# A change to a kernel

A Trainium2 kernel in Tile for eight cores. Each change is traced through the code before it is run; then its result is given, and at the end why.

## The inputs

From the reference program:

~~~python
D_MODEL = 2048
BATCH = 1
SEQ = 256
DEPTH = 1
RET_QK_DIM = 128
RET_V_DIM = 256
RET_HEADS = D_MODEL // RET_V_DIM
RET_QK_WIDTH = RET_HEADS * RET_QK_DIM
RET_WIDTH = RET_HEADS * RET_V_DIM
CHUNK = 128
DIFF_HEAD_DIM = 128
DIFF_V_DIM = 2 * DIFF_HEAD_DIM
DIFF_HEADS = D_MODEL // DIFF_V_DIM
DIFF_QK_WIDTH = DIFF_HEADS * 2 * DIFF_HEAD_DIM
DIFF_WIDTH = DIFF_HEADS * DIFF_V_DIM
Q_BLOCK = 128
ROPE_THETA = 10000.0
NORM_EPS = 1e-6
SUBLN_EPS = 1e-5
SPLIT_SIZES = (RET_QK_WIDTH, RET_QK_WIDTH, RET_WIDTH, RET_WIDTH,
               DIFF_QK_WIDTH, DIFF_QK_WIDTH, DIFF_WIDTH, DIFF_WIDTH,
               D_MODEL, D_MODEL)
SPLIT_POINTS = tuple(int(v) for v in np.cumsum(SPLIT_SIZES)[:-1])
IN_WIDTH = int(sum(SPLIT_SIZES))
kernel_name = 'hybrid_retention_diffattn_gated_block'
_drawn_inputs = setup_float32
def setup_float32(seed: int = 0) -> dict:
    key = jax.random.key(0)
    ks = jax.random.split(key, 12)
    f32 = jnp.float32
    x = jax.random.normal(ks[0], (BATCH, SEQ, D_MODEL), f32)
    norm_w = 1.0 + 0.02 * jax.random.normal(ks[1], (DEPTH, D_MODEL), f32)
    w_in = jax.random.normal(ks[2], (DEPTH, D_MODEL, IN_WIDTH), f32) * D_MODEL ** -0.5
    w_ret_up = jax.random.normal(ks[3], (DEPTH, RET_WIDTH, D_MODEL), f32) * RET_WIDTH ** -0.5
    w_diff_up = jax.random.normal(ks[4], (DEPTH, DIFF_WIDTH, D_MODEL), f32) * DIFF_WIDTH ** -0.5
    w_out = jax.random.normal(ks[5], (DEPTH, D_MODEL, D_MODEL), f32) * D_MODEL ** -0.5
    lambda_q1 = 0.1 * jax.random.normal(ks[6], (DEPTH, DIFF_HEAD_DIM), f32)
    lambda_k1 = 0.1 * jax.random.normal(ks[7], (DEPTH, DIFF_HEAD_DIM), f32)
    lambda_q2 = 0.1 * jax.random.normal(ks[8], (DEPTH, DIFF_HEAD_DIM), f32)
    lambda_k2 = 0.1 * jax.random.normal(ks[9], (DEPTH, DIFF_HEAD_DIM), f32)
    subln_w = 1.0 + 0.02 * jax.random.normal(ks[10], (DEPTH, DIFF_V_DIM), f32)
    final_norm_w = 1.0 + 0.02 * jax.random.normal(ks[11], (D_MODEL,), f32)
    return {'x': x, 'norm_w': norm_w, 'w_in': w_in, 'w_ret_up': w_ret_up,
            'w_diff_up': w_diff_up, 'w_out': w_out, 'lambda_q1': lambda_q1,
            'lambda_k1': lambda_k1, 'lambda_q2': lambda_q2, 'lambda_k2': lambda_k2,
            'subln_w': subln_w, 'final_norm_w': final_norm_w}
def setup_float32(seed=0):
    import zlib
    import numpy as np
    out = dict(_drawn_inputs(seed))
    spreads = {}
    factors = {'norm_w': 3.48,
     'lambda_q1': 30.988,
     'lambda_q2': 4.15,
     'lambda_k2': 5.648,
     'subln_w': 22.432,
     'final_norm_w': 8.457,
     'lambda_k1': 2.671}
    for name, (base, spread) in spreads.items():
        noise = np.random.default_rng([zlib.crc32(name.encode()), seed]).standard_normal(out[name].shape)
        drawn = base * np.exp(spread * noise) if base else spread * noise
        out[name] = jnp.asarray(drawn.astype(out[name].dtype))
    for name, factor in factors.items():
        out[name] = (out[name] * factor).astype(out[name].dtype)
    return out
def setup_inputs():
    return {k: jnp.asarray(v).astype(jnp.bfloat16) for k, v in setup_float32(0).items()}
~~~

## The kernel

This version passes the check below.

~~~python
import math
import numpy as np
import concourse.bass as bass
import concourse.tile as tile
from concourse import masks, mybir
F32 = mybir.dt.float32
BF16 = mybir.dt.bfloat16
F16 = mybir.dt.float16
ALU = mybir.AluOpType
ACT = mybir.ActivationFunctionType
AX = mybir.AxisListType
D = 2048
S = 256
P = 128
KT = 16
R8 = ("core_a", "core_b", "hbm")
GROUPS = [list(range(8))]
def input_shard_spec():
    return {
        "w_ret_up": (None, None, R8),
        "w_diff_up": (None, None, R8),
        "w_out": (None, None, R8),
    }
def _tables():
    pos = np.arange(S, dtype=np.float64)
    ret_f = np.exp(-math.log(10000.0) * np.linspace(0.0, 1.0, 64))
    rope_f = 10000.0 ** (-np.arange(0, 128, 2) / 128.0)
    tabs = np.zeros((P, 4, S), np.float32)
    for i, f in enumerate((ret_f, rope_f)):
        ang = (pos[:, None] * f[None, :]).T
        tabs[:64, 2 * i] = np.cos(ang)
        tabs[64:, 2 * i] = np.cos(ang)
        tabs[:64, 2 * i + 1] = np.sin(ang)
        tabs[64:, 2 * i + 1] = -np.sin(ang)
    dec = np.zeros((8, P, 384), np.float32)
    k = np.arange(P)[:, None]
    j = np.arange(S)[None, :]
    for h in range(8):
        lg = np.log1p(-np.exp2(-5.0 - h))
        t = np.where(j >= k, np.exp(lg * np.maximum(j - k, 0)), 0.0)
        dec[h, :, :256] = t
        dec[h, :, 256:] = t[:, :128]
    return tabs.astype(np.float16), dec.astype(np.float16)
def kernel(tc: tile.TileContext, ins: dict, outs: list) -> None:
    nc = tc.nc
    with (
        tc.tile_pool(name="cst", bufs=1) as cst,
        tc.tile_pool(name="wts", bufs=1) as wts,
        tc.tile_pool(name="act", bufs=1) as act,
        tc.tile_pool(name="ps", bufs=8, space=bass.MemoryType.PSUM) as psp,
        tc.manual_schedule(),
    ):
        _body(tc, nc, ins, outs, cst, wts, act, psp)
def _body(tc, nc, ins, outs, cst, wts, act, psp):
    V, A, G, T, SY = nc.vector, nc.scalar, nc.gpsimd, nc.tensor, nc.sync
    tabs_np, dec_np = _tables()
    tabs_d = nc.inline_tensor(tabs_np, name="rot_tabs")
    dec_d = nc.inline_tensor(dec_np, name="decay_tab")
    x = ins["x"].rearrange("o (t p) d -> p (o t) d", p=P)
    w_in = ins["w_in"].rearrange("o (k p) n -> p (o k) n", p=P)
    out = outs[0].rearrange("o (t p) d -> p (o t) d", p=P)
    def bank(name, shape, dt=F32):
        return psp.tile(shape, dt, name=name, tag="bank")
    def f2k(name, shape):
        return act.tile(shape, F32, name=name, tag="f2k", bufs=6)
    zero = cst.tile([P, 512], BF16, name="zero")
    V.memset(zero[:], 0.0)
    ident = cst.tile([P, P], BF16, name="ident")
    masks.make_identity(nc, ident[:])
    xchunks = [(0, 2), (2, 4), (4, 6), (6, 8), (8, 12), (12, 16)]
    xs = {}
    def loadx(i, eng):
        a, b = xchunks[i]
        t = act.tile([P, 2, (b - a) * P], BF16, name=f"x{i}")
        eng.dma_start(out=t[:], in_=x[:, :, a * P:b * P])
        for k in range(a, b):
            xs[k] = (t, k - a)
    wqk, wv = {}, {}
    def view(off, n, stride):
        w = n * 8
        j0, dj = off // w, stride // w
        return w_in.rearrange("p k (j c) -> p k j c", c=w)[:, :, j0:j0 + dj + 1:dj, :]
    def dma2(eng, t, src):
        if t.shape[1] == 1:
            eng.dma_start(out=t[:], in_=src)
        else:
            for j in range(2):
                eng.dma_start(out=t[:, :, j, :], in_=src[:, :, j, :])
    def w1_parts(ks, pid, alloc=True):
        a, b = ks
        n = b - a
        h128, h256 = bass.ds(pid * 128, 128), bass.ds(pid * 256, 256)
        d = q = v = None
        if alloc:
            d = wts.tile([P, n, 2, 256], BF16, name=f"wd{a}")
            q = wts.tile([P, n, 2, 128], BF16, name=f"wq{a}")
            v = wts.tile([P, n, 2, 256], BF16, name=f"wv{a}")
            for i in range(n):
                wqk[a + i] = (d, q, i)
                wv[a + i] = (v, i)
        return (
            (d, view(6144, 256, 2048)[:, a:b, :, h256]),
            (q, view(0, 128, 1024)[:, a:b, :, h128]),
            (v, view(2048, 256, 8192)[:, a:b, :, h256]),
        )
    pid_a = A.partition_id()
    loadx(0, SY)
    loadx(1, SY)
    nw_raw = cst.tile([KT, P], BF16, name="nw_raw")
    SY.dma_start(out=nw_raw[:], in_=ins["norm_w"].rearrange("o (k p) -> (o k) p", p=P))
    pid = SY.partition_id()
    p0, p1 = w1_parts((0, 1), pid_a), w1_parts((1, 2), pid_a)
    q0, q1 = w1_parts((0, 1), pid, False), w1_parts((1, 2), pid, False)
    for i, (c, d) in enumerate(((p0, p1), (p0, p1), (q0, q1))):
        dma2(SY if i == 2 else A, p0[i][0], c[i][1])
        dma2(SY if i == 2 else A, p1[i][0], d[i][1])
    c2, c4, c8, c12 = (w1_parts(ks, pid) for ks in ((2, 4), (4, 8), (8, 12), (12, 16)))
    a2 = w1_parts((2, 4), pid_a, False)
    loadx(2, A)
    dma2(A, c2[0][0], a2[0][1])
    warm = cst.tile([P, 1], F32, name="warm")
    A.activation(warm[:], zero[:, 0:1], ACT.Exp)
    tabs = cst.tile([P, 4, S], F16, name="tabs")
    for i in (1, 2):
        dma2(SY, *c2[i])
    loadx(3, SY)
    dma2(SY, *c4[0])
    dma2(SY, *c4[2])
    loadx(4, SY)
    dma2(SY, *c4[1])
    dma2(SY, *c8[0])
    loadx(5, SY)
    dma2(SY, *c8[1])
    dma2(SY, *c8[2])
    SY.dma_start(out=tabs[:], in_=tabs_d[:, :, :])
    for i in range(3):
        dma2(SY, *c12[i])
    h256 = bass.ds(pid * 256, 256)
    wz, wg = {}, {}
    xres = cst.tile([P, 2, 256], BF16, name="xres")
    fw = cst.tile([P, 256], BF16, name="fw")
    lam_raw = cst.tile([4, P], BF16, name="lam_raw")
    dec = cst.tile([P, 384], F16, name="dec")
    subw = cst.tile([P, 256], BF16, name="subw")
    for dst, v, nm in ((wz, view(4096, 256, 8192), "wz"), (wg, view(14336, 256, 2048), "wg")):
        for a, n in ((0, 4), (4, 4), (8, 8)) if nm == "wz" else ((0, 8), (8, 8)):
            t = wts.tile([P, n, 2, 256], BF16, name=f"{nm}{a}")
            dma2(SY, t, v[:, a:a + n, :, h256])
            for i in range(n):
                dst[a + i] = (t, i)
            if nm == "wz" and a == 4:
                SY.dma_start(out=dec[:], in_=dec_d[bass.ds(pid, 1), :, :].rearrange("o p n -> p (o n)"))
                SY.dma_start(out=subw[:], in_=ins["subln_w"][0:1, :].broadcast_to([P, 256]))
            if nm == "wg" and a == 0:
                SY.dma_start(out=xres[:], in_=x[:, :, h256])
                SY.dma_start(out=fw[:], in_=ins["final_norm_w"][h256].unsqueeze(0).broadcast_to([P, 256]))
    wu = {}
    def load_up(nm, eng, halves=(0, 8)):
        if nm not in wu:
            wu[nm] = wts.tile([P, KT, 256], BF16, name=nm)
        src = ins[nm].rearrange("o (k p) n -> p (o k) n", p=P)
        for a in halves:
            eng.dma_start(out=wu[nm][:, a:a + 8, :], in_=src[:, a:a + 8, :])
    load_up("w_ret_up", SY)
    load_up("w_diff_up", SY, (0,))
    cmask = cst.tile([P, P], BF16, name="cmask")
    masks.make_causal_mask(nc, cmask[:], mask_val=-1e30)
    ones = cst.tile([P, P], F32, name="ones")
    G.memset(ones[:], 1.0)
    onesb = cst.tile([P, P], BF16, name="onesb")
    G.memset(onesb[:], 1.0)
    mhalf = cst.tile([P, 2], F32, name="mhalf")
    G.memset(mhalf[:], -0.5)
    epsf = cst.tile([P, 1], F32, name="epsf")
    G.memset(epsf[:], 1e-6)
    def rsqrt_cols(name, ss, inv_n, eps):
        m = cst.tile([P, 2], F32, name=name + "_m")
        G.tensor_scalar(m[:], ss[:], inv_n, eps, ALU.mult, ALU.add)
        r = cst.tile([P, 2], F32, name=name)
        G.tensor_tensor(r[:], m[:], mhalf[:], ALU.pow)
        return r
    p_dq = bank("p_dq", [P, 2, S])
    p_dk = bank("p_dk", [P, 2, S])
    p_rqk = bank("p_rqk", [P, 2, S])
    p_v = [bank(f"p_v{rt}", [P, 512]) for rt in range(2)]
    for i in range(4):
        pb = (p_dq, p_dk, p_rqk)[i % 3]
        T.matmul(pb[:].rearrange("p a s -> p (a s)"), zero[:, 0:P], zero[:], start=True, stop=i < 1)
    nwp = bank("nwp", [P, KT], BF16)
    nw = cst.tile([P, KT], F32, name="nw")
    ident2 = cst.tile([P, P], BF16, name="ident2")
    V.tensor_scalar(ident2[:], ident[:], 2.0, None, ALU.mult)
    xT = {}
    pt = {}
    ssp = cst.tile([P, 2, 6], F32, name="ssp")
    def squares(c):
        a, b = xchunks[c]
        for rt in range(2):
            junk = act.tile([P, 512], BF16, name="junk", bufs=2)
            A.activation(junk[:, 0:(b - a) * P], xs[a][0][:, rt, :], ACT.Square, accum_out=ssp[:, rt, c:c + 1])
    def transposes(c):
        a, b = xchunks[c]
        p = bank(f"xt{c}", [P, b - a, S], BF16)
        xt = xs[a][0]
        for i in range(b - a):
            for rt in range(2):
                T.transpose(p[:, i, rt * P:(rt + 1) * P], xt[:, rt, i * P:(i + 1) * P], ident[:])
        if c == 0:
            T.transpose(nwp[:], nw_raw[:], ident[:KT, :KT])
            V.tensor_copy(nw[:], nwp[:])
        for i in range(b - a):
            kt = a + i
            t = act.tile([P, S], BF16, name=f"xT{kt}")
            V.tensor_scalar(t[:], p[:, i, :], nw[:, kt:kt + 1], None, ALU.mult)
            xT[kt] = t
        if c < 5:
            squares(c)
    def pass_qk(pb, sel, kts):
        for j in range(2):
            for kt in kts:
                d, q, i = wqk[kt]
                w = q[:, i, j, :] if sel is None else d[:, i, sel, j * P:(j + 1) * P]
                T.matmul(pb[:, j, :], w, xT[kt][:], start=False, stop=kt == KT - 1 and j == 1)
    def pass_v(kts, between=None):
        for rt in range(2):
            if rt and between:
                between()
            for kt in kts:
                v, i = wv[kt]
                T.matmul(p_v[rt][:], xT[kt][:, rt * P:(rt + 1) * P], v[:, i, :, :].rearrange("p j c -> p (j c)"),
                         start=kt == 0, stop=kt == KT - 1)
    def pass1(a, b):
        pass_qk(p_dq, 0, range(a, b))
        pass_qk(p_dk, 1, range(a, b))
        pass_qk(p_rqk, None, range(a, b))
        pass_v(range(a, b))
    transposes(0)
    transposes(1)
    pass_qk(p_dq, 0, range(0, 2))
    pass_qk(p_dk, 1, range(0, 2))
    pass_qk(p_rqk, None, range(0, 2))
    pass_v(range(0, 2), lambda: transposes(2))
    pass_qk(p_dq, 0, range(2, 4))
    pass_qk(p_dk, 1, range(2, 4))
    pass_qk(p_rqk, None, range(2, 4))
    pass_v(range(2, 4), lambda: transposes(3))
    pass_qk(p_dq, 0, range(4, 8))
    pass_qk(p_dk, 1, range(4, 8))
    pass_v(range(4, 8), lambda: transposes(4))
    pass_qk(p_rqk, None, range(4, 8))
    pass_qk(p_dq, 0, range(8, 12))
    for i, nl in enumerate(("lambda_q1", "lambda_k1", "lambda_q2", "lambda_k2")):
        A.dma_start(out=lam_raw[i:i + 1, :], in_=ins[nl][0:1, :])
    x5 = xs[12][0]
    junk = act.tile([P, 512], BF16, name="junk", bufs=2)
    A.activation(junk[:], x5[:, 0, :], ACT.Square, accum_out=ssp[:, 0, 5:6])
    junk = act.tile([P, 512], BF16, name="junkv")
    V.scalar_tensor_tensor(junk[:], x5[:, 1, :], 1.0, x5[:, 1, :], ALU.mult, ALU.mult, accum_out=ssp[:, 1, 5:6])
    transposes(5)
    pass_qk(p_dk, 1, range(8, 12))
    ss = cst.tile([P, 2], F32, name="ss")
    V.tensor_reduce(ss[:], ssp[:], AX.X, ALU.add)
    r = rsqrt_cols("r", ss, 1.0 / D, 1e-6)
    rhi = cst.tile([P, 2], BF16, name="rhi")
    V.tensor_copy(rhi[:], r[:])
    rlo = cst.tile([P, 2], F32, name="rlo")
    V.tensor_tensor(rlo[:], r[:], rhi[:], ALU.subtract)
    dgs = act.tile([P, 2, 2, P], BF16, name="dgs")
    for i, src in enumerate((r, rlo)):
        for rt in range(2):
            V.tensor_scalar(dgs[:, i, rt, :], ident[:], src[:, rt:rt + 1], None, ALU.mult)
    hr = cst.tile([P, 2], F32, name="hr")
    V.tensor_scalar(hr[:], r[:], 0.5, None, ALU.mult)
    pass_qk(p_rqk, None, range(8, 12))
    def row_bcast():
        rb_ps = bank("rb_ps", [P, S])
        for i in range(2):
            T.matmul(rb_ps[:], onesb[:], dgs[:, i, :, :].rearrange("p t c -> p (t c)"), start=i == 0, stop=i == 1)
        A.copy(rb[:], rb_ps[:])
        for i in (3, 2, 1, 0):
            G.tensor_tensor(tabr[:, i, :], tabs[:, i, :], rb[:], ALU.mult)
    rb = cst.tile([P, S], F32, name="rb")
    tabr = cst.tile([P, 4, S], F32, name="tabr")
    pass_v(range(8, 12), row_bcast)
    pass_qk(p_dq, 0, range(12, 16))
    pass_qk(p_dk, 1, range(12, 16))
    pass_qk(p_rqk, None, range(12, 16))
    pass_v(range(12, 16))
    o_ret = act.tile([P, 8, 2, S], BF16, name="o_ret")
    o_diff = act.tile([P, 8, 2, S], BF16, name="o_diff")
    m_0 = act.tile([P, 8, 2, P], BF16, name="m_0")
    m_1 = [act.tile([P, 8, P], BF16, name=f"m_1{i}") for i in range(2)]
    h_all = [act.tile([P, 8, 130], F32, name=f"h_{i}") for i in range(2)]
    shared = [t[:] for t in (o_ret, o_diff, m_0, *m_1, *h_all)]
    def rotary(name, pb, ti):
        cos = tabr[:, ti:ti + 1, :].broadcast_to([P, 2, S])
        sin = tabr[:, ti + 1:ti + 2, :].broadcast_to([P, 2, S])
        t1 = f2k(name + "_t1", [P, 2, S])
        t2 = f2k(name + "_t2", [P, 2, S])
        o = act.tile([P, 2, S], BF16, name=name)
        V.tensor_tensor(t2[0:64], pb[64:128], sin[64:128], ALU.mult)
        V.tensor_tensor(t2[64:128], pb[0:64], sin[0:64], ALU.mult)
        V.tensor_tensor(t1[:], pb[:], cos, ALU.mult)
        G.tensor_tensor(o[:], t1[:], t2[:], ALU.add)
        return o
    p_z = [bank(f"p_z{rt}", [P, 512]) for rt in range(2)]
    def zproj(n0, n1):
        for n in range(n0, n1):
            ha, m = divmod(n, KT)
            rt, i8 = divmod(m, 8)
            kt = ha * 8 + i8
            w, i = wz[kt]
            T.matmul(p_z[rt][:], xT[kt][:, rt * P:(rt + 1) * P], w[:, i, :, :].rearrange("p j c -> p (j c)"),
                     start=kt == 0, stop=kt == KT - 1)
    p_g = {}
    def gproj(n0, n1):
        for n in range(n0, n1):
            b, m = divmod(n, 2 * KT)
            cb, kt = divmod(m, KT)
            if n % (2 * KT) == 0:
                p_g[b] = bank(f"p_g{b}", [P, 2, S])
            w, i = wg[kt]
            T.matmul(p_g[b][:, cb, :], w[:, i, b, cb * P:(cb + 1) * P], xT[kt][:], start=kt == 0, stop=kt == KT - 1)
    with tc.collective(replica_groups=GROUPS, shared_outs=shared, sems=11) as cc:
        def gather(i, dst, src, pat):
            cc.remote_dma_broadcast_einops(dst[:], src[:], remote_sem=cc.sems[i], repeat=pat)
            cc.wait_inc(cc.sems[i], 16, acquire=[dst[:]])
        dq = rotary("dq", p_dq, 2)
        dk = rotary("dk", p_dk, 2)
        vv = []
        for rt in range(2):
            t = act.tile([P, 512], BF16, name=f"v{rt}")
            A.activation(t[:], p_v[rt][:], ACT.Copy, scale=r[:, rt:rt + 1])
            vv.append(t)
        rqk = rotary("rqk", p_rqk, 0)
        zproj(0, 4)
        scale = 128.0 ** -0.5
        sds = []
        for qb in range(2):
            n = 128 * (qb + 1)
            sd = bank(f"s_d{qb}", [P, 2, n])
            for c in range(2):
                T.matmul(sd[:, c, :], dq[:, c, qb * P:(qb + 1) * P], dk[:, c, 0:n], start=True, stop=False)
                T.matmul(sd[:, c, n - P:n], ident[:], cmask[:], start=False, stop=True)
            sds.append(sd)
        attn = act.tile([P, 384], BF16, name="attn")
        soft = []
        for qb in range(2):
            sd = sds[qb]
            mx = cst.tile([P, 2], F32, name=f"mx{qb}")
            V.tensor_reduce(mx[:], sd[:], AX.X, ALU.max)
            nb = cst.tile([P, 2], F32, name=f"nb{qb}")
            V.tensor_scalar(nb[:], mx[:], -scale, None, ALU.mult)
            pe = act.tile([P, 2, 128 * (qb + 1)], BF16, name=f"pe{qb}")
            sm = cst.tile([P, 2], F32, name=f"sm{qb}")
            for c in range(2):
                A.activation(pe[:, c, :], sd[:, c, :], ACT.Exp, bias=nb[:, c:c + 1], scale=scale,
                             accum_out=sm[:, c:c + 1])
            soft.append((pe, sm))
        zproj(4, 7)
        lp = bank("lp", [P, 4], BF16)
        T.transpose(lp[:], lam_raw[:], ident[:4, :4])
        lt = cst.tile([P, 4], F32, name="lt")
        V.tensor_copy(lt[:], lp[:])
        lj = cst.tile([P, 2], F32, name="lj")
        V.tensor_tensor(lj[:], lt[:, 0:4:2], lt[:, 1:4:2], ALU.mult)
        zproj(7, 9)
        s_ret = bank("s_ret", [P, 384])
        T.matmul(s_ret[:, 0:256], rqk[:, 1, 0:128], rqk[:, 0, :], start=True, stop=True)
        T.matmul(s_ret[:, 256:384], rqk[:, 1, 128:256], rqk[:, 0, 128:256], start=True, stop=True)
        pT_ret = act.tile([P, 384], BF16, name="pT_ret")
        V.scalar_tensor_tensor(pT_ret[:], s_ret[:], scale, dec[:], ALU.mult, ALU.mult)
        zproj(9, 11)
        ls = bank("ls", [P, 2])
        T.matmul(ls[:], ones[:], lj[:], start=True, stop=True)
        le = cst.tile([P, 2], F32, name="le")
        A.activation(le[:], ls[:], ACT.Exp)
        nlam = cst.tile([P, 1], F32, name="nlam")
        V.tensor_tensor(nlam[:], le[:, 1:2], le[:, 0:1], ALU.subtract)
        V.tensor_scalar(nlam[:], nlam[:], -0.2, None, ALU.add)
        for qb in range(2):
            n = 128 * (qb + 1)
            pe, sm = soft[qb]
            rc = cst.tile([P, 2], F32, name=f"rc{qb}")
            V.reciprocal(rc[:], sm[:])
            rl = cst.tile([P, 1], F32, name=f"rl{qb}")
            V.tensor_tensor(rl[:], rc[:, 1:2], nlam[:], ALU.mult)
            t1 = act.tile([P, n], F32, name=f"at{qb}")
            V.tensor_scalar(t1[:], pe[:, 1, :], rl[:], None, ALU.mult)
            a0 = 128 * qb
            V.scalar_tensor_tensor(attn[:, a0:a0 + n], pe[:, 0, :], rc[:, 0:1], t1[:], ALU.mult, ALU.add)
        zproj(11, 14)
        def head_out(nm, pT, vcol):
            o_ps = bank(nm + "_o", [P, 2, 256])
            vs = [vv[rt][:, vcol:vcol + 256] for rt in range(2)]
            T.matmul(o_ps[:, 0, :], pT[:, 0:128], vs[0], start=True, stop=True)
            T.matmul(o_ps[:, 1, :], pT[:, 128:256], vs[0], start=True, stop=False)
            T.matmul(o_ps[:, 1, :], pT[:, 256:384], vs[1], start=False, stop=True)
            return o_ps
        def head_stat(nm, o_ps, eps, gain):
            so = cst.tile([P, 2], F32, name=nm + "_so")
            for qb in range(2):
                junk = act.tile([P, 256], BF16, name="junk2", bufs=2)
                A.activation(junk[:], o_ps[:, qb, :], ACT.Square, accum_out=so[:, qb:qb + 1])
            rs = rsqrt_cols(nm + "_rs", so, 1.0 / 256, eps)
            sc = cst.tile([P, 2], F32, name=nm + "_sc")
            V.scalar_tensor_tensor(sc[:], rs[:], gain, hr[:], ALU.mult, ALU.mult)
            return sc
        def head_gate(nm, o_ps, sc, zz):
            ogs = []
            for qb in range(2):
                og = act.tile([P, 256], BF16, name="og", bufs=4)
                V.scalar_tensor_tensor(og[:], o_ps[:, qb, :], sc[:, qb:qb + 1], zz[qb], ALU.mult, ALU.mult)
                ogs.append(og)
            return ogs
        def head_send(nm, ogs, dst, si):
            oT_ps = bank(nm + "_oT", [P, 2, S], BF16)
            for qb in range(2):
                for eb in range(2):
                    T.transpose(oT_ps[:, eb, qb * P:(qb + 1) * P], ogs[qb][:, eb * P:(eb + 1) * P], ident[:])
            oT = act.tile([P, 2, S], BF16, name=nm + "_oTs")
            A.copy(oT[:], oT_ps[:])
            gather(si, dst, oT, "R p e s -> S p R e s")
        o_r = head_out("hr", pT_ret, 0)
        sc_r = head_stat("hr", o_r, 1e-6, 1.0)
        zproj(14, 20)
        at_ps = bank("at_ps", [P, 384], BF16)
        for b in range(3):
            T.transpose(at_ps[:, b * P:(b + 1) * P], attn[:, b * P:(b + 1) * P], ident[:])
        pT_diff = act.tile([P, 384], BF16, name="pT_diff")
        A.copy(pT_diff[:], at_ps[:])
        zproj(20, 25)
        o_d = head_out("hd", pT_diff, 256)
        sc_d = head_stat("hd", o_d, 1e-5, 0.8)
        zproj(25, 32)
        zr, zd = [], []
        for rt in range(2):
            th = f2k("th", [P, 512])
            A.activation(th[:], p_z[rt][:], ACT.Tanh, scale=hr[:, rt:rt + 1])
            zz = act.tile([P, 512], BF16, name=f"zz{rt}")
            V.scalar_tensor_tensor(zz[:], th[:], 1.0, p_z[rt][:], ALU.add, ALU.mult)
            zzd = act.tile([P, 256], BF16, name=f"zzd{rt}")
            G.tensor_tensor(zzd[:], zz[:, 256:512], subw[:], ALU.mult)
            zr.append(zz[:, 0:256])
            zd.append(zzd[:])
        og_r = head_gate("hr", o_r, sc_r, zr)
        og_d = head_gate("hd", o_d, sc_d, zd)
        gproj(0, 16)
        head_send("hr", og_r, o_ret, 0)
        load_up("w_diff_up", A, (8,))
        gproj(16, 22)
        head_send("hd", og_d, o_diff, 1)
        load_up("w_out", A)
        gproj(22, 32)
        tg = []
        def gate(b):
            gr = f2k(f"gr{b}", [P, 2, S])
            V.tensor_tensor(gr[:], p_g[b][:], rb[:].unsqueeze(1).broadcast_to([P, 2, S]), ALU.mult)
            t = act.tile([P, 2, S], F32, name=f"tg{b}")
            A.activation(t[:], gr[:], ACT.Tanh, scale=0.5)
            tg.append(t)
        gate(0)
        gproj(32, 64)
        gate(1)
        A.activation(warm[:], epsf[:], ACT.Sqrt)
        u_ret = bank("u_ret", [P, 2, S])
        u_d0 = bank("u_d0", [P, 2, P])
        u_d = [[u_d0[:, i, :] for i in range(2)], [bank(f"u_d1{i}", [P, P])[:] for i in range(2)]]
        def up_ret(cb, rows):
            for kt in range(KT):
                T.matmul(u_ret[:, cb, rows], wu["w_ret_up"][:, kt, cb * P:(cb + 1) * P],
                         o_ret[:, kt // 2, kt % 2, rows], start=kt == 0, stop=kt == KT - 1)
        def up_diff(hf, cb):
            rows = slice(hf * P, (hf + 1) * P)
            for kt in range(KT):
                T.matmul(u_d[hf][cb], wu["w_diff_up"][:, kt, cb * P:(cb + 1) * P],
                         o_diff[:, kt // 2, kt % 2, rows], start=kt == 0, stop=kt == KT - 1)
        m1 = f2k("m1", [P, 2, S])
        def mix_ret(cbs, rows):
            V.scalar_tensor_tensor(m1[:, cbs, rows], tg[0][:, cbs, rows], 1.0, u_ret[:, cbs, rows], ALU.add, ALU.mult)
        def mix(hf, cbs, u):
            rows = slice(hf * P, (hf + 1) * P)
            n = cbs.stop - cbs.start
            m2 = act.tile([P, n, P], F32, name=f"m2{hf}{cbs.start}")
            V.scalar_tensor_tensor(m2[:], tg[1][:, cbs, rows], 1.0, u, ALU.add, ALU.mult)
            mx = act.tile([P, n, P], BF16, name=f"mix{hf}{cbs.start}")
            V.tensor_tensor(mx[:], m2[:], m1[:, cbs, rows], ALU.add)
            return mx
        r0, r1, full = slice(0, P), slice(P, S), slice(0, S)
        up_ret(0, full)
        up_ret(1, r0)
        up_diff(0, 0)
        up_diff(0, 1)
        mix_ret(slice(0, 2), r0)
        mx = mix(0, slice(0, 2), u_d0[:])
        gather(2, m_0, mx, "R p c s -> S p R c s")
        up_ret(1, r1)
        mix_ret(slice(0, 2), r1)
        for cb in range(2):
            up_diff(1, cb)
            mx = mix(1, slice(cb, cb + 1), u_d[1][cb].unsqueeze(1))
            cc.remote_dma_broadcast_einops(m_1[cb][:], mx[:].rearrange("p c s -> p (c s)"), remote_sem=cc.sems[3 + cb],
                                           repeat="R p s -> S p R s")
            cc.wait_inc(cc.sems[3 + cb], 16, acquire=[m_1[cb][:]])
        hps = {}
        def residual(hf, c0, n):
            hps[hf, c0] = bank(f"hp{hf}{c0}", [P, n])
            T.matmul(hps[hf, c0][:], ident2[:], xres[:, hf, c0:c0 + n], start=True, stop=False)
        def out_part(hf, c0, n, dst, si, ss_at, between=None):
            hp = hps[hf, c0]
            cols = slice(c0, c0 + n)
            for i in range(KT):
                if hf == 0:
                    kt, w = i, m_0[:, i // 2, i % 2, :]
                else:
                    kt = 2 * (i % 8) + i // 8
                    w = m_1[i // 8][:, i % 8, :]
                T.matmul(hp[:], w, wu["w_out"][:, kt, cols], start=False, stop=i == KT - 1)
            m = n // 2
            d0 = 1 if ss_at == 0 else 0
            hs = act.tile([P, m + 1], F32, name=f"hs{hf}{c0}")
            data = hs[:, d0:d0 + m]
            split = c0 > 0
            if split:
                hq = cst.tile([P, 1], F32, name=f"hq{hf}")
            ss = hq[:] if split else hs[:, ss_at:ss_at + 1]
            junk = act.tile([P, 256], BF16, name="junk3", bufs=2)
            A.activation(junk[:, 0:n], hp[:], ACT.Square, scale=0.5, accum_out=ss)
            if split:
                send(si + 1, dst[:, :, m:m + 1], ss)
            if between:
                between()
            V.scalar_tensor_tensor(data.bitcast(BF16), hp[:], 0.5, fw[:, cols], ALU.mult, ALU.mult)
            if split:
                send(si, dst[:, :, 0:m], data)
            else:
                send(si, dst, hs[:])
        def send(si, dst, src):
            cc.remote_dma_broadcast_einops(dst, src, remote_sem=cc.sems[si], repeat="R p c -> S p R c")
            cc.wait_inc(cc.sems[si], 16, acquire=[dst])
        def rms_a(nm, sums):
            fs = cst.tile([P, 1], F32, name="fs" + nm)
            V.tensor_reduce(fs[:], sums, AX.XY, ALU.add)
            fm = cst.tile([P, 1], F32, name="fm" + nm)
            A.activation(fm[:], fs[:], ACT.Sqrt, scale=1.0 / D, bias=epsf[:])
            return fs, fm
        def rms_b(nm, fm):
            fr = cst.tile([P, 1], F32, name="fr" + nm)
            V.reciprocal(fr[:], fm[:])
            return fr
        def scale_piece(hf, fr, a, b, eng):
            hv = h_all[hf][:, a:b, 1:129].bitcast(BF16)
            dst = out[:, hf, :].rearrange("p (r c) -> p r c", c=256)[:, a:b, :]
            if eng is A:
                A.activation(hv, hv, ACT.Copy, scale=fr[:])
            else:
                V.tensor_scalar(hv, hv, fr[:], None, ALU.mult)
            (A if eng is A and hf else SY).dma_start(out=dst, in_=hv)
        def part(hf, c, between=None):
            out_part(hf, c * 128, 128, h_all[hf][:, :, c * 65:c * 65 + 65], 5 + 3 * hf + c, c * 64, between)
        st = {}
        def stat0():
            st["fm"] = rms_a("0", h_all[0][:, :, 0:130:129])[1]
        def scale0():
            st["fr"] = rms_b("0", st["fm"])
            scale_piece(0, st["fr"], 0, 3, V)
        for hf in range(2):
            for c0 in (0, 128):
                residual(hf, c0, 128)
        part(0, 0)
        part(0, 1)
        part(1, 0, stat0)
        part(1, 1, scale0)
        scale_piece(0, st["fr"], 3, 6, V)
        scale_piece(0, st["fr"], 6, 8, A)
        fs1, fm1 = rms_a("1", h_all[1][:, :, 0:130:129])
        fr1 = rms_b("1", fm1)
        scale_piece(1, fr1, 0, 2, V)
        scale_piece(1, fr1, 6, 8, A)
        scale_piece(1, fr1, 2, 4, V)
        scale_piece(1, fr1, 4, 6, V)
~~~

## The check

Each version is built for the chip and then run in the instruction-level simulator with its race detector on. The run must end, and the outputs must be finite and agree with the reference within bounds. A version can fail by a data race, a semaphore race, a deadlock, NaN or inf, wrong values, a read of memory that it has not written, or a refusal by the build. The simulator fills memory that was never written with NaN and refuses most reads of bytes that still belong to an earlier tile. Tile gives a tile its slot at its first write; tiles of one tag take their slots in the order in which the code first writes them, while other ready work may be reordered; a deadlock over slots is found when the kernel is built. The race detector takes semaphore waits and drains, with what follows from them, as order. Queue order serves between TensorE's matmuls and transposes, except in the row-tile case below; on another engine it does not order a compute instruction's write after an earlier compute instruction's read, whatever the distance. It also counts as data races, when nothing orders them, two engines on one PSUM bank and 32-partition quadrant, reads included; two matmuls from different row tiles of one tiling mode into one bank and quadrant; and two Pool instructions in which different Q7 cores both read or both write the same 16 partitions, the cores being counted from each operand's start partition. A wait on an engine's compute instruction covers its earlier compute instructions. Most reads of SBUF or PSUM bytes last written under another tensor's name are refused, padding included.

## Change 1, to the kernel above

~~~diff
--- before.py
+++ after.py
@@ -1,3 +1,4 @@
+import contextlib
 import math
 import numpy as np
 import concourse.bass as bass
@@ -49,9 +50,10 @@
         tc.tile_pool(name="act", bufs=1) as act,
         tc.tile_pool(name="ps", bufs=8, space=bass.MemoryType.PSUM) as psp,
         tc.manual_schedule(),
+        contextlib.ExitStack() as es,
     ):
-        _body(tc, nc, ins, outs, cst, wts, act, psp)
-def _body(tc, nc, ins, outs, cst, wts, act, psp):
+        _body(tc, nc, ins, outs, cst, wts, act, psp, es)
+def _body(tc, nc, ins, outs, cst, wts, act, psp, es):
     V, A, G, T, SY = nc.vector, nc.scalar, nc.gpsimd, nc.tensor, nc.sync
     tabs_np, dec_np = _tables()
     tabs_d = nc.inline_tensor(tabs_np, name="rot_tabs")
@@ -67,7 +69,7 @@
     V.memset(zero[:], 0.0)
     ident = cst.tile([P, P], BF16, name="ident")
     masks.make_identity(nc, ident[:])
-    xchunks = [(0, 2), (2, 4), (4, 6), (6, 8), (8, 12), (12, 16)]
+    xchunks = [(0, 2), (2, 4), (4, 6), (6, 8)]
     xs = {}
     def loadx(i, eng):
         a, b = xchunks[i]
@@ -123,18 +125,22 @@
     tabs = cst.tile([P, 4, S], F16, name="tabs")
     for i in (1, 2):
         dma2(SY, *c2[i])
+    x_own = act.tile([P, 2, P], BF16, name="x_own")
+    SY.dma_start(out=x_own[:], in_=x[:, :, D // 2:][:, :, bass.ds(pid * 128, 128)])
+    nwo_raw = cst.tile([1, P], BF16, name="nwo_raw")
+    SY.dma_start(out=nwo_raw[:], in_=ins["norm_w"][0:1, D // 2:][:, bass.ds(pid * 128, 128)])
     loadx(3, SY)
     dma2(SY, *c4[0])
     dma2(SY, *c4[2])
-    loadx(4, SY)
     dma2(SY, *c4[1])
     dma2(SY, *c8[0])
-    loadx(5, SY)
     dma2(SY, *c8[1])
     dma2(SY, *c8[2])
-    SY.dma_start(out=tabs[:], in_=tabs_d[:, :, :])
-    for i in range(3):
+    for i in range(2):
         dma2(SY, *c12[i])
+    SY.dma_start(out=tabs[:, 2:4, :], in_=tabs_d[:, 2:4, :])
+    for a in (0, 2):
+        dma2(SY, c12[2][0][:, a:a + 2], c12[2][1][:, a:a + 2])
     h256 = bass.ds(pid * 256, 256)
     wz, wg = {}, {}
     xres = cst.tile([P, 2, 256], BF16, name="xres")
@@ -148,6 +154,8 @@
             dma2(SY, t, v[:, a:a + n, :, h256])
             for i in range(n):
                 dst[a + i] = (t, i)
+            if nm == "wz" and a == 0:
+                SY.dma_start(out=tabs[:, 0:2, :], in_=tabs_d[:, 0:2, :])
             if nm == "wz" and a == 4:
                 SY.dma_start(out=dec[:], in_=dec_d[bass.ds(pid, 1), :, :].rearrange("o p n -> p (o n)"))
                 SY.dma_start(out=subw[:], in_=ins["subln_w"][0:1, :].broadcast_to([P, 256]))
@@ -179,6 +187,17 @@
         r = cst.tile([P, 2], F32, name=name)
         G.tensor_tensor(r[:], m[:], mhalf[:], ALU.pow)
         return r
+    o_ret = act.tile([P, 8, 2, S], BF16, name="o_ret")
+    o_diff = act.tile([P, 8, 2, S], BF16, name="o_diff")
+    m_0 = act.tile([P, 8, 2, P], BF16, name="m_0")
+    m_1 = [act.tile([P, 8, P], BF16, name=f"m_1{i}") for i in range(2)]
+    h_all = [act.tile([P, 8, 130], F32, name=f"h_{i}") for i in range(2)]
+    xg = act.tile([P, 8, S + 4], BF16, name="xg")
+    shared = [t[:] for t in (xg, o_ret, o_diff, m_0, *m_1, *h_all)]
+    cc = es.enter_context(tc.collective(replica_groups=GROUPS, shared_outs=shared, sems=12))
+    def gather(i, dst, src, pat):
+        cc.remote_dma_broadcast_einops(dst[:], src[:], remote_sem=cc.sems[i], repeat=pat)
+        cc.wait_inc(cc.sems[i], 16, acquire=[dst[:]])
     p_dq = bank("p_dq", [P, 2, S])
     p_dk = bank("p_dk", [P, 2, S])
     p_rqk = bank("p_rqk", [P, 2, S])
@@ -192,7 +211,7 @@
     V.tensor_scalar(ident2[:], ident[:], 2.0, None, ALU.mult)
     xT = {}
     pt = {}
-    ssp = cst.tile([P, 2, 6], F32, name="ssp")
+    ssp = cst.tile([P, 2, 4], F32, name="ssp")
     def squares(c):
         a, b = xchunks[c]
         for rt in range(2):
@@ -213,8 +232,23 @@
             t = act.tile([P, S], BF16, name=f"xT{kt}")
             V.tensor_scalar(t[:], p[:, i, :], nw[:, kt:kt + 1], None, ALU.mult)
             xT[kt] = t
-        if c < 5:
-            squares(c)
+        squares(c)
+    def own_block():
+        p = bank("p_own", [P, S + 2], BF16)
+        for rt in range(2):
+            T.transpose(p[:, rt * P:(rt + 1) * P], x_own[:, rt, :], ident[:])
+        T.transpose(p[:, S:S + 1], nwo_raw[:], ident[:1, :1])
+        nwo = cst.tile([P, 1], F32, name="nwo")
+        V.tensor_copy(nwo[:], p[:, S:S + 1])
+        xo = act.tile([P, S + 4], BF16, name="xo")
+        for rt in range(2):
+            junk = act.tile([P, 512], BF16, name="junk", bufs=2)
+            A.activation(junk[:, 0:P], x_own[:, rt, :], ACT.Square,
+                         accum_out=xo[:, S + 2 * rt:S + 2 * rt + 2].bitcast(F32))
+        V.tensor_scalar(xo[:, 0:S], p[:, 0:S], nwo[:], None, ALU.mult)
+        gather(11, xg, xo, "R p c -> S p R c")
+        for i in range(8):
+            xT[8 + i] = xg[:, i, 0:S]
     def pass_qk(pb, sel, kts):
         for j in range(2):
             for kt in kts:
@@ -246,20 +280,18 @@
     pass_v(range(2, 4), lambda: transposes(3))
     pass_qk(p_dq, 0, range(4, 8))
     pass_qk(p_dk, 1, range(4, 8))
-    pass_v(range(4, 8), lambda: transposes(4))
+    own_block()
+    pass_v(range(4, 8))
     pass_qk(p_rqk, None, range(4, 8))
     pass_qk(p_dq, 0, range(8, 12))
     for i, nl in enumerate(("lambda_q1", "lambda_k1", "lambda_q2", "lambda_k2")):
         A.dma_start(out=lam_raw[i:i + 1, :], in_=ins[nl][0:1, :])
-    x5 = xs[12][0]
-    junk = act.tile([P, 512], BF16, name="junk", bufs=2)
-    A.activation(junk[:], x5[:, 0, :], ACT.Square, accum_out=ssp[:, 0, 5:6])
-    junk = act.tile([P, 512], BF16, name="junkv")
-    V.scalar_tensor_tensor(junk[:], x5[:, 1, :], 1.0, x5[:, 1, :], ALU.mult, ALU.mult, accum_out=ssp[:, 1, 5:6])
-    transposes(5)
     pass_qk(p_dk, 1, range(8, 12))
     ss = cst.tile([P, 2], F32, name="ss")
-    V.tensor_reduce(ss[:], ssp[:], AX.X, ALU.add)
+    ssl = cst.tile([P, 2], F32, name="ssl")
+    V.tensor_reduce(ssl[:], ssp[:], AX.X, ALU.add)
+    V.tensor_reduce(ss[:], xg[:, :, S:S + 4].bitcast(F32).rearrange("p r t -> p t r"), AX.X, ALU.add)
+    V.tensor_tensor(ss[:], ss[:], ssl[:], ALU.add)
     r = rsqrt_cols("r", ss, 1.0 / D, 1e-6)
     rhi = cst.tile([P, 2], BF16, name="rhi")
     V.tensor_copy(rhi[:], r[:])
@@ -277,7 +309,7 @@
         for i in range(2):
             T.matmul(rb_ps[:], onesb[:], dgs[:, i, :, :].rearrange("p t c -> p (t c)"), start=i == 0, stop=i == 1)
         A.copy(rb[:], rb_ps[:])
-        for i in (3, 2, 1, 0):
+        for i in (3, 2):
             G.tensor_tensor(tabr[:, i, :], tabs[:, i, :], rb[:], ALU.mult)
     rb = cst.tile([P, S], F32, name="rb")
     tabr = cst.tile([P, 4, S], F32, name="tabr")
@@ -285,13 +317,8 @@
     pass_qk(p_dq, 0, range(12, 16))
     pass_qk(p_dk, 1, range(12, 16))
     pass_qk(p_rqk, None, range(12, 16))
-    pass_v(range(12, 16))
-    o_ret = act.tile([P, 8, 2, S], BF16, name="o_ret")
-    o_diff = act.tile([P, 8, 2, S], BF16, name="o_diff")
-    m_0 = act.tile([P, 8, 2, P], BF16, name="m_0")
-    m_1 = [act.tile([P, 8, P], BF16, name=f"m_1{i}") for i in range(2)]
-    h_all = [act.tile([P, 8, 130], F32, name=f"h_{i}") for i in range(2)]
-    shared = [t[:] for t in (o_ret, o_diff, m_0, *m_1, *h_all)]
+    pass_v(range(12, 14))
+    pass_v(range(14, 16))
     def rotary(name, pb, ti):
         cos = tabr[:, ti:ti + 1, :].broadcast_to([P, 2, S])
         sin = tabr[:, ti + 1:ti + 2, :].broadcast_to([P, 2, S])
@@ -321,10 +348,7 @@
                 p_g[b] = bank(f"p_g{b}", [P, 2, S])
             w, i = wg[kt]
             T.matmul(p_g[b][:, cb, :], w[:, i, b, cb * P:(cb + 1) * P], xT[kt][:], start=kt == 0, stop=kt == KT - 1)
-    with tc.collective(replica_groups=GROUPS, shared_outs=shared, sems=11) as cc:
-        def gather(i, dst, src, pat):
-            cc.remote_dma_broadcast_einops(dst[:], src[:], remote_sem=cc.sems[i], repeat=pat)
-            cc.wait_inc(cc.sems[i], 16, acquire=[dst[:]])
+    if True:
         dq = rotary("dq", p_dq, 2)
         dk = rotary("dk", p_dk, 2)
         vv = []
@@ -332,6 +356,8 @@
             t = act.tile([P, 512], BF16, name=f"v{rt}")
             A.activation(t[:], p_v[rt][:], ACT.Copy, scale=r[:, rt:rt + 1])
             vv.append(t)
+        for i in (1, 0):
+            V.tensor_tensor(tabr[:, i, :], tabs[:, i, :], rb[:], ALU.mult)
         rqk = rotary("rqk", p_rqk, 0)
         zproj(0, 4)
         scale = 128.0 ** -0.5
~~~

### Trace

1. The diff, in order.
 - `contextlib` is imported. `es` is entered last in `kernel` and passed to `_body`.
 - `xchunks` drops to four entries (k-tiles 0 to 7). `loadx(4)` and `loadx(5)` go.
 - `x_own` [128,2,128] and `nwo_raw` [1,128] are loaded on SY at a `pid` offset.
 - `tabs` is loaded in two DMAs (2:4, later 0:2). The last `c12` part is split by k.
 - The shared tiles and the collective move up. `xg` [128,8,260] bf16 joins them; sems go from 11 to 12.
 - `ssp` shrinks to [128,2,4]; `squares(c)` runs always.
 - `own_block` adds the bank `p_own`, the tiles `nwo` and `xo`, a gather on sem 11, and `xT[8..15]` as views of `xg`.
 - `transposes(4)`, `transposes(5)` and the `x5` squares go.
 - `ss` becomes the reduction of `xg` plus `ssl`.
 - `tabr` rows 1 and 0 move from G to V. The last `pass_v` is split in two.

2. Context order. `contextlib.ExitStack() as es` stands after the pools and `manual_schedule`, so the collective closes first, with the pools and the schedule still open. The old `with` also closed at the end of `_body`, inside them. The body under `if True:` still uses the names `cc` and `gather`, both defined earlier in `_body`.

3. Chunks. Remaining `transposes` calls are c = 0, 1, 2, 3. First: `xs[0]`, k-tiles 0 and 1. Middle: c = 2, tiles 4 and 5. Last: c = 3, tiles 6 and 7. `loadx` runs for 0, 1, 2 and 3, so each chunk has its DMA. `squares` writes `ssp[:, rt, c:c + 1]` for c = 0..3 and rt = 0..1, all eight columns of [2,4]. No column is left unwritten before `V.tensor_reduce(ssl[:], ssp[:], AX.X, ALU.add)`. Does anything still use `xs[12]`? Its only reader was the removed `x5` block.

4. Own block addresses. `x[:, :, D // 2:][:, :, bass.ds(pid * 128, 128)]` gives columns 1024 + 128·pid: core 0 takes 1024..1151, core 3 takes 1408..1535, core 7 takes 1920..2047. That is k-tile 8 + pid. The norm weight slice has the same offset. `pid` is SY's value and SY issues both DMAs, after `pid = SY.partition_id()`. The receiver maps `xT[8 + i] = xg[:, i, 0:S]`, and "R p c -> S p R c" puts rank R at index R, the pattern `send` uses. Rank order matches heads and columns already gathered by the same rule.

5. `p_own` is [128,258] bf16, 516 bytes, in one bank. Two transposes fill 0..127 and 128..255. The third, `p[:, S:S + 1]`, has one element at byte 512. Could an odd count spoil a neighbour? The Trainium skill's PSUM page says a 2-byte transpose writes whole 4-byte words and pairs a lone last slot with zero; that slot is column 257, inside the tile and never read. It also says such a transpose overwrites rather than accumulates, so stale bits do not enter. Operands: `nwo_raw` [1,128] and `ident[:1, :1]`, contraction 1, output [128,1]. Reads of `p` are by V alone and follow the T writes by tracked dependence.

6. `xo` is 260 bf16. Who writes all 520 bytes before the send? V writes 0:256. ACT accumulators write `xo[:, 256:258]` and `xo[:, 258:260]` as fp32, at bytes 512 and 516, both multiples of 4. Everything is covered, under the name `xo`, and the two engines touch disjoint bytes. The DMA depends on all three writers.

7. Gather 11. Earlier indices: 0, 1, 2, 3, 4, then `5 + 3 * hf + c` with the split's `si + 1`: 5, 6, 7 and 8, 9, 10. Index 11 is new, and 12 sems hold 0..11. Each core sends before it waits, and nothing before the send depends on a peer's payload, so no cycle of cores arises. `xg` is written by nothing else, so an early peer's write cannot clobber live data. `acquire=[dst[:]]` covers the whole of `xg`, both for the T reads of 0:256 and V's read of 256:260.

8. Matmul operands. `xT[8][:]` is an AP of [128,256] bf16, row start i·520 bytes, innermost step 1. The slices `xT[kt][:, rt * P:(rt + 1) * P]` work on an AP as on a tile. The first use of k-tile 8 is `pass_qk(p_dq, 0, range(8, 12))`, after `own_block` has filled the dictionary. Later readers `zproj` and `gproj` find all 16 keys.

9. Sum of squares. `xg[:, :, S:S + 4].bitcast(F32)` becomes [128,8,2] with row step 130 and offset 128 in fp32 units; 260 and 256 are even, so the view is exact. Rearranged to p t r, reduction over r gives two totals over k-tiles 8..15. Adding `ssl` gives all 2048 columns once each. Output is fp32, so no low-precision accumulation.

10. Tables. G multiplies rows 3 and 2 after `tabs[:, 2:4, :]` is loaded. V multiplies rows 1 and 0 after the second DMA, and `rotary("rqk", p_rqk, 0)` follows it in code. Rows 2 and 3 serve dq and dk only. V's inputs `tabs` and `rb` both start at partition 0, so the VectorE page's hang over different quadrants does not arise.

11. The split weight load. `c12[2][0][:, a:a + 2]` has shape [128,2,2,256], so `dma2` takes the two-DMA branch; a = 0 and 2 cover four k-tiles. `pass_v(range(12, 14))` then `(14, 16)` issue kt 12, 13, 14, 15 per row tile; `start` only at kt 0, `stop` only at 15. Interleaving `p_v0` and `p_v1` stays in separate banks.

12. PSUM slots, by first write: dq, dk, rqk, xt0, nwp, xt1, v0, xt2, v1, xt3, own, rb, z0, s_d0 and on. Five are held through pass 1, and three rotate: xt0, nwp and xt1 are freed by V copies needing no later T work. `p_own` is freed likewise by the `nwo` copy and the scaling. One tile fewer than before passes through, and the tail order is unaltered. No wait cycle. SBUF shrinks: `xg`, `xo`, `x_own` and the two small weights replace x4, x5, eight `xT` tiles and `junkv`.

13. Weighing. Nothing above was followed to a failure. The riskiest new access is the T read of `xg` before peers' data lands; `cc.wait_inc(cc.sems[i], 16, acquire=[dst[:]])` closes it. Smaller doubts stay with the one-column transpose and the early collective entry, for which no printed line shows a fault. The forecast is a pass.

Verdict before the run: it passes the check (chance of passing: 82 in 100).

### Result

The version produced NaN or inf.

~~~text
concourse.bass_interp.WorkerFailure: Worker process crashed during simulation: 3 (exit code 1), 4 (exit code 1), 5 (exit code 1), 7 (exit code 1), 8 (exit code 1)
Worker 3 raised bass_rust.NonfiniteError: xo_363 has 1 nan elements, 0.0030048076923076925%
(The other workers' errors are in this exception's `raised`, and on stderr.)
~~~

## Trying a fix

Worker 3's message gives one NaN in `xo`, 0.0030048 percent: 1 of 128 · 260 = 33280 bf16 elements. The errors of workers 4, 5, 7 and 8 are not printed. Change 1 declares `xo` as BF16 and lets the two `ACT.Square` calls put fp32 sums into columns 256 to 259 through `bitcast(F32)`. Seen as bf16, each sum's low half is arbitrary mantissa bits. About 1 pattern in 256 has all eight exponent bits set, and a core has 256 such halves, so about one nonfinite element per core is expected. The sums themselves are finite. The repair can carry them under their own dtype: an F32 tile, with bf16 data as the bitcast part, since a pair of finite bf16 values is a finite fp32. `hs` and `h_all` already do this. `xg` has the same slip and needs the same form.

~~~diff
--- before.py
+++ after.py
@@ -193,5 +193,5 @@
     m_1 = [act.tile([P, 8, P], BF16, name=f"m_1{i}") for i in range(2)]
     h_all = [act.tile([P, 8, 130], F32, name=f"h_{i}") for i in range(2)]
-    xg = act.tile([P, 8, S + 4], BF16, name="xg")
+    xg = act.tile([P, 8, P + 2], F32, name="xg")
     shared = [t[:] for t in (xg, o_ret, o_diff, m_0, *m_1, *h_all)]
     cc = es.enter_context(tc.collective(replica_groups=GROUPS, shared_outs=shared, sems=12))
@@ -241,13 +241,13 @@
         nwo = cst.tile([P, 1], F32, name="nwo")
         V.tensor_copy(nwo[:], p[:, S:S + 1])
-        xo = act.tile([P, S + 4], BF16, name="xo")
+        xo = act.tile([P, P + 2], F32, name="xo")
         for rt in range(2):
             junk = act.tile([P, 512], BF16, name="junk", bufs=2)
             A.activation(junk[:, 0:P], x_own[:, rt, :], ACT.Square,
-                         accum_out=xo[:, S + 2 * rt:S + 2 * rt + 2].bitcast(F32))
-        V.tensor_scalar(xo[:, 0:S], p[:, 0:S], nwo[:], None, ALU.mult)
+                         accum_out=xo[:, P + rt:P + rt + 1])
+        V.tensor_scalar(xo[:, 0:P].bitcast(BF16), p[:, 0:S], nwo[:], None, ALU.mult)
         gather(11, xg, xo, "R p c -> S p R c")
         for i in range(8):
-            xT[8 + i] = xg[:, i, 0:S]
+            xT[8 + i] = xg[:, i, 0:P].bitcast(BF16)
     def pass_qk(pb, sel, kts):
         for j in range(2):
@@ -291,5 +291,5 @@
     ssl = cst.tile([P, 2], F32, name="ssl")
     V.tensor_reduce(ssl[:], ssp[:], AX.X, ALU.add)
-    V.tensor_reduce(ss[:], xg[:, :, S:S + 4].bitcast(F32).rearrange("p r t -> p t r"), AX.X, ALU.add)
+    V.tensor_reduce(ss[:], xg[:, :, P:P + 2].rearrange("p r t -> p t r"), AX.X, ALU.add)
     V.tensor_tensor(ss[:], ss[:], ssl[:], ALU.add)
     r = rsqrt_cols("r", ss, 1.0 / D, 1e-6)
~~~

Each row stays 520 bytes: 128 fp32 words hold 256 bf16 values and two words hold the sums. Every word is finite as fp32, and matmuls see only the bf16 part. Space, semaphore 11 and all dependences are unchanged. The new risk is a bitcast view as a matmul operand, which no other printed line uses. A later fault in the early collective or the order of the reads could have been hidden by the stop. A pass is more likely. Chance of passing: 85 in 100.

The patched version passed the check.

The pass bears out the cause and shows that matmuls accept the bitcast views of `xg`. It quiets the check only: the bytes, offsets and order are those of the failing version, which stopped before it gave results, and nothing of the change or its overlap is given up. No printed tile still keeps fp32 sums under a BF16 name. The `xg` half was not run alone. The patched version was not run on a chip.

## Why change 1 failed

The deciding rule is finiteness in the dtype of the view through which an operand is read; that this view was bf16 here, the send's `src[:]` of `xo` with no bitcast, fits the message and its count. Before the change the sums of x lay in `ssp`, an F32 tile apart from the bf16 data, and where types were mixed, in `hs`, the sends read the sums through F32 views, which protected them.

On a chip the same-dtype copy moves the bytes and the reader takes the sums as fp32, so only the checker objects.

The trace in hindsight. Step 6 went wrong. It asked who writes all 520 bytes and noted "ACT accumulators write `xo[:, 256:258]` and `xo[:, 258:260]` as fp32", then checked only alignment, coverage, overlap and the DMA's dependence on the writers. That these bytes are also four bf16 elements in a tile declared BF16 was never put as a question, although the check lists "NaN or inf" among its failures. Step 9 had no such gap on the receiving side: the sums in `xg` are read only through that fp32 view, and the bf16 reads of `xg` take only columns 0:256.

The printed code held the clue: `hs` in `out_part` is declared F32 and its bf16 data are the bitcast part, `data.bitcast(BF16)`, the reverse of `xo`. A count of the low halves over eight cores, 2048 in all, would have made a trip on some core almost certain. Step 3 has a false sentence that did not decide the run: `transposes(5)` also read `xs[12]`, through `xt = xs[a][0]` with a = 12, so the `x5` block was not its only reader; both were removed, so nothing still uses it. The counts of steps 4 (the `pid` offsets), 7 (sem 11) and 12 (the bank order) hold on recount.

To carry over. When a change packs fp32 values into a tile declared bf16, ask whether any instruction or DMA reads them through a bf16 view, as a send without a bitcast does, and whether a finiteness check on their low halves as bf16 would trip; packing bf16 data into an F32 tile and sending it as F32 avoids that here.
